# A change to a kernel

A Trainium2 kernel in raw Bass. Each change is traced through the code before it is run; then its result is given, and at the end why.

## The inputs

From the reference program:

~~~python
D_MODEL = 1024
BATCH = 1
SEQ = 512
DEPTH = 2
DEC_BATCH = 8
DEC_SEQ = 4
PAST_LEN = 4096
PAGE_SIZE = 128
MIX_WIDTH = D_MODEL
HEAD_DIM = 64
A_HEADS = 4
A_WIDTH = A_HEADS * HEAD_DIM
A_CHUNK = 128
B_GROUPS = 4
B_WIDTH = MIX_WIDTH // 4
CONV_W = 3
C_HEADS = 8
C_WIDTH = C_HEADS * HEAD_DIM
RET_CHUNK = 128
ROPE_BASE = 10000.0
D_FF = -(-8 * D_MODEL // (3 * 256)) * 256
IN_COLS = 2 * A_WIDTH + 3 * B_WIDTH + 4 * C_WIDTH
EPS = 1e-6
kernel_name = 'hybrid_gmlp_shortconv_retention_step'
_drawn_inputs = setup_inputs
def setup_inputs(seed: int = 0) -> dict:
    key = jax.random.key(seed)
    ks = jax.random.split(key, 24)
    nrm = jax.random.normal
    f32 = jnp.float32
    return {
        'x_prompt': nrm(ks[0], (BATCH, SEQ, D_MODEL), f32),
        'x_sample': nrm(ks[1], (DEC_BATCH, DEC_SEQ, D_MODEL), f32),
        'state_ret': nrm(ks[2], (DEPTH, DEC_BATCH, C_HEADS, HEAD_DIM, HEAD_DIM), f32),
        'state_conv': nrm(ks[3], (DEPTH, DEC_BATCH, CONV_W - 1, B_WIDTH), f32),
        'w_in': nrm(ks[4], (DEPTH, D_MODEL, IN_COLS), f32) * D_MODEL ** -0.5,
        'w_out': nrm(ks[5], (DEPTH, MIX_WIDTH, D_MODEL), f32) * MIX_WIDTH ** -0.5,
        'w_s': nrm(ks[6], (DEPTH, A_HEADS, A_CHUNK, A_CHUNK), f32) * A_CHUNK ** -0.5,
        'b_s': 1.0 + 0.1 * nrm(ks[7], (DEPTH, A_HEADS, A_CHUNK), f32),
        'ln_g': 1.0 + 0.05 * nrm(ks[8], (DEPTH, A_WIDTH), f32),
        'ln_b': 0.02 * nrm(ks[9], (DEPTH, A_WIDTH), f32),
        'conv_w': nrm(ks[10], (DEPTH, CONV_W, B_WIDTH), f32) * CONV_W ** -0.5,
        'g_pre_mix': 1.0 + 0.05 * nrm(ks[11], (DEPTH, D_MODEL), f32),
        'g_post_mix': 1.0 + 0.05 * nrm(ks[12], (DEPTH, D_MODEL), f32),
        'g_pre_ffn': 1.0 + 0.05 * nrm(ks[13], (DEPTH, D_MODEL), f32),
        'g_post_ffn': 1.0 + 0.05 * nrm(ks[14], (DEPTH, D_MODEL), f32),
        'w_gate': nrm(ks[15], (DEPTH, D_MODEL, D_FF), f32) * D_MODEL ** -0.5,
        'w_up': nrm(ks[16], (DEPTH, D_MODEL, D_FF), f32) * D_MODEL ** -0.5,
        'w_down': nrm(ks[17], (DEPTH, D_FF, D_MODEL), f32) * D_FF ** -0.5,
    }
def setup_inputs(seed=0):
    import zlib
    import numpy as np
    out = dict(_drawn_inputs(seed))
    spreads = {}
    factors = {'ln_b': 2.877}
    for name, (base, spread) in spreads.items():
        noise = np.random.default_rng([zlib.crc32(name.encode()), seed]).standard_normal(out[name].shape)
        drawn = base * np.exp(spread * noise) if base else spread * noise
        out[name] = __import__('jax').numpy.asarray(drawn.astype(out[name].dtype))
    for name, factor in factors.items():
        out[name] = (out[name] * factor).astype(out[name].dtype)
    return out
~~~

## The kernel

This version passes the check below. Parts that the changes do not touch are left out, as marked.

~~~python
from contextlib import ExitStack
import numpy as np
import concourse.bass as bass
from concourse import mybir
F32 = mybir.dt.float32
F32R = mybir.dt.float32r
ACT = mybir.ActivationFunctionType
ALU = mybir.AluOpType
P = 128
DEPTH, D, FF = 2, 1024, 2816
SEQ, DB, DS = 512, 8, 4
NS = DB * DS
T = SEQ + NS
H2 = T // 2
CH = 128
NC = SEQ // CH
HEADS, HD, AHEADS = 8, 64, 4
HP = HEADS // 2
AW = BW = 256
INC = 3328
KT = D // P
FT = FF // P
EPS = 1e-6
K01, K23, V01, V23, Q01, Q23, AV, AU, BB, BC, BX, G01, G23 = range(13)
WIN_COLUMNS = [7, 8, 9, 10, 5, 6, 1, 0, 2, 3, 4, 11, 12]
N_WIN = 2 * len(WIN_COLUMNS)
N_WOUT = 8
N_FFN = 4 * (FF // 256)
DOWN = [(pair, sum(ks[:i]), nk)
        for pair, ks in enumerate(3 * [[4, 4, 4, 4, 4, 2]] + [[2, 2, 2, 2, 4, 4, 4, 2]])
        for i, nk in enumerate(ks)]
DOWN_TAIL = 3
N_DOWN = len(DOWN)
OUT0, FFN0, DOWN0 = N_WIN, N_WIN + N_WOUT, N_WIN + N_WOUT + N_FFN
UNITS = DOWN0 + N_DOWN
RING = 4
USES = [sum(1 for u in range(UNITS) if u % RING == s) for s in range(RING)]
LEAD = 2
TASKS_AFTER = {
# ... lines 40 to 45 left out
TASK = {name: n + 1 for n, name in enumerate(t for ts in TASKS_AFTER.values() for t in ts)}
OUT_ORDER = [(0, 0), (1, 0), (0, 1), (1, 1), (2, 0), (2, 1), (3, 0), (3, 1)]
OUTPUTS = [(0, 0), (0, 1), (1, 0), (1, 1), (2, 0), (3, 0), (NC, 0), (2, 1), (3, 1), (NC, 1)]
BY_SCALAR, BY_VECTOR = [0, 1, 2, 3, 4, 5, 6, 8], [7, 9]
OUT_LAST = {2: 0, 3: 1, 5: 2, 7: 3}
G_PRE_MIX, G_POST_MIX, G_PRE_FFN, G_POST_FFN, CONV = 0, 8, 16, 24, 32
NPRM = 38
C_ID, C_BLK, C_CDEC, C_CDECS, C_KDEC, C_KDECS, C_BMASK, C_REP, C_SEL = 0, 128, 256, 260, 264, 272, 280, 288, 320
N_CONST = 576
T_DM, T_DMS, T_COS, T_SIN, T_QD, T_QDS, T_TRIL, T_TRILS = 0, 1024, 1280, 1824, 2368, 2880, 2912, 3040
N_TAB = 3072
def tables():
# ... lines 58 to 64 left out
    for hp in range(HP):
# ... lines 66 to 73 left out
    for hp in range(2):
# ... lines 75 to 87 left out
    pos = np.concatenate([np.arange(SEQ), np.tile(4096 + np.arange(DS), DB)]).astype(f)
# ... lines 89 to 92 left out
    for hp in range(HP):
# ... lines 94 to 100 left out
def by_parity(h):
    return 4 * (h % 2) + h // 2
class Signal:
    def __init__(self, sem, per_layer):
        self.sem, self.per, self.n = sem, per_layer, 0
    def at(self, layer, n):
        return layer * self.per + n
VEC_OWN = 37
class Own(Signal):
    def mark(self, ins):
        ins.then_inc(self.sem, 1)
        self.n += 1
        return self.n
def build(nc, x_prompt, x_sample, state_ret, state_conv, w_in, w_out, w_s, b_s, ln_g, ln_b, conv_w,
# ... lines 115 to 117 left out
    with ctx:
        at = [(nc.sbuf_base + 31) // 32 * 32]
        def sb(name, shape, dt=F32, where=None):
            size = 4 * int(np.prod(shape[1:]))
            if where is None:
                where = at[0]
                at[0] += (size + 31) // 32 * 32
            buf = nc.alloc_sbuf_tensor_at(name, shape, dt, offset=where)
            place[name] = where
            return buf
        place = {}
        cst = sb("cst", [P, N_CONST])
# ... lines 130 to 139 left out
        E = [sb(f"evac{i}", [P, 2, T]) for i in range(2)]
# ... lines 141 to 151 left out
        tab = sb("tab", [P, N_TAB])
        v_tok = sb("v_tok", [P, NC + 1, 512])
        k_tok = sb("k_tok", [P, NC + 1, 512])
        qo = sb("qo", [P, HP, T])
# ... lines 156 to 159 left out
        qds = sb("qds", [P, HP, 2, DB, DS])
        probs = sb("probs", [P, 2, HEADS, CH])
        ws_in = sb("ws_in", [P, AHEADS, CH], F32, place["probs"])
        vexp = sb("vexp", [NS, 4, DB, HD], F32, place["probs"])
# ... lines 164 to 178 left out
        st_s = sb("st_s", [P, HP, DB, HD])
# ... lines 180 to 184 left out
        probs_s = sb("probs_s", [NS, HEADS, NS], F32, place["ln"])
# ... lines 186 to 192 left out
        ps = ctx.enter_context(nc.psum_tensor("ps", [P, 8, 512], F32))
        def sem(name):
            return ctx.enter_context(nc.semaphore(name))
        def signal(name, per=0):
            return Signal(sem(name), per)
# ... lines 198 to 234 left out
        mix_pe = signal("mix_pe", len(TASK))
# ... lines 236 to 239 left out
        probs_made, q_decayed, state_made = signal("probs_made", 5), signal("q_decayed", 4), signal("state_made", 4)
# ... lines 241 to 245 left out
        z_made, z_last_made, z_rows_made = signal("z_made", 1), signal("z_last_made", 1), signal("z_rows_made", 1)
        b_made = signal("b_made", 1)
        ab_hi_made, ab_lo_made = signal("ab_hi_made", 2), signal("ab_lo_made", 2)
        values_spread, sample_state = signal("values_spread", 2), signal("sample_state", 4)
# ... lines 250 to 254 left out
        def cols(half):
            return slice(H2 * half, H2 * half + H2)
        def bank_pair(group, half):
            return ps[:, 4 * group + 2 * half:4 * group + 2 * half + 2, 0:H2]
        def load_chunk(eng, c):
            src = x_prompt[0, P * c:P * c + P, :] if c < NC else x_sample.rearrange("b t d -> (b t) d")
            eng.dma_start(xrow[0:rows_of(c), c, :], src).then_inc(x_landed[c], 16)
        def rows_out(eng, n, copy, done):
            c, kq = OUTPUTS[n]
            eng.wait_ge(final_turned, n + 1)
            copy(xrow[0:rows_of(c), c, 512 * kq:512 * kq + 512], ps[0:rows_of(c), output_bank(n), :]).then_inc(done, 1)
        def output_bank(n):
            return [0, 1, 4, 5, 2, 3, 6, 7][n % 8]
        def rows_of(c):
            return P if c < NC else NS
        def square_room(half, pair):
            if pair == 0:
                return acc[:, :, cols(half)]
            e, h = [((1, 0), (0, 0), (1, 1)), ((0, 1), (1, 0), (0, 0))][half][pair - 1]
            return E[e][:, :, cols(h)]
        def alone(eng):
            eng.sem_inc(waits_carried, 1)
        def pair_done(eng, layer, half, done, n, pos, more=0):
            if half == 0:
                eng.wait_ge(done.sem, done.at(layer, n))
            else:
                eng.wait_ge(w_used[pos % RING], USES[pos % RING] * layer + pos // RING + more + 2)
        def over(ap, shape):
            return ap.to_broadcast(shape)
        @block.sync
        def _(sp):
            def load(layer, pos, more, src, nk=4):
                s = pos % RING
                sp.wait_ge(w_used[s], USES[s] * layer + pos // RING + more + 1)
                alone(sp)
                sp.dma_start(w_raw[s][:, 0:nk, :], src).then_inc(w_landed[s], 16)
            def part(w, layer, k0, nk, c0):
                rows = w[bass.ds(layer, 1), P * k0:P * (k0 + nk), bass.ds(c0, 256)]
                return rows.rearrange("o (k p) c -> p (o k) c", p=P)
            sp.dma_start(cst[:], const).then_inc(const_landed, 16)
            for c in (1, 3, NC):
                load_chunk(sp, c)
# ... lines 297 to 317 left out
        def _(pool):
# ... lines 319 to 322 left out
            with pool.Fori(0, DEPTH) as l:
# ... lines 324 to 327 left out
                def table_in(dst, src):
                    pool.dma_start(dst, src).then_inc(tables_landed.sem, 16)
# ... lines 330 to 339 left out
                def store(dst, src):
                    pool.dma_start(dst, src).then_inc(stored.sem, 16)
                pool.wait_ge(vn_made.sem, vn_made.at(l, 2))
                alone(pool)
                store(chunkv_sample[one].rearrange("o b t h d -> (o b t) (h d)"), vn[0:NS, NC, :])
                pool.wait_ge(z_rows_made.sem, z_rows_made.at(l, 1))
                alone(pool)
                store(conv_prompt[one].rearrange("o b w c -> (o b w) c"), z_rows[0:2, :])
# ... lines 348 to 351 left out
                for r in range(2):
                    pool.wait_ge(sample_state.sem, sample_state.at(l, 2 * r + 2))
                    alone(pool)
                    for hp in range(2 * r, 2 * r + 2):
# ... lines 356 to 361 left out
        def _(pe):
# ... lines 363 to 387 left out
            def unit(layer, pos, more, ks, source, group, first, last, done=None, before_half=lambda half: None):
                for half in range(2):
                    before_half(half)
                    unit_half(layer, pos, more, ks, source, group, half, first, last, done)
            def from_h(k):
                return h_hi[:, k, :], h_lo[:, k, :]
            def from_mix(k):
                if k < 2:
                    return ab_hi[:, k, :], a_lo[:, k, :]
                if k < 4:
                    return ab_hi[:, k, :], b_lo[:, k - 2, :]
                return c_hi[:, k - 4, :], c_lo[:, k - 4, :]
            def from_f(k):
                return f_hi[:, k, :], f_lo[:, k, :]
            def sum_squares(layer, squares, n, sums, bank, half):
                pe.wait_ge(squares.sem, squares.at(layer, n))
                for ct in range(2):
                    mm = pe.matmul(ps[:, bank, 0:H2], ones[:], acc[:, ct, cols(half)],
                                   start=(ct == 0), stop=(ct == 1))
                mm.then_inc(sums.sem, 1)
# ... lines 408 to 410 left out
                        def h_ready(k):
                            n = 16 * norm + 8 * half + k + 1
                            pe.wait_ge(h_hi_made.sem, h_hi_made.at(layer, n))
                            pe.wait_ge(h_lo_made.sem, h_lo_made.at(layer, n))
# ... lines 415 to 444 left out
            with pe.Fori(0, DEPTH) as l:
                task = [0]
                def task_done(ins):
                    ins.then_inc(mix_pe.sem, 1)
                    task[0] += 1
                def after(signal, n):
                    pe.wait_ge(signal.sem, signal.at(l, n))
                def setup_weights():
                    pe.wait_ge(tables_landed.sem, tables_landed.at(l, 16 * 13))
                    pe.wait_ge(win_out.sem, win_out.at(l, 4))
                    pe.matmul(ps[:, 5, 0:512], ones[0:1, :], ln_row[:].rearrange("p a c -> p (a c)"),
                              start=True, stop=True)
                    for h in range(AHEADS):
                        tr = transpose(ps[:, 4, P * h:P * h + P], ws_in[:, h, :], ident)
                    task_done(tr)
                def setup_rows():
                    after(spatial_made, 1)
                    for hp in range(2):
                        pe.matmul(ps[:, 7, CH * hp:CH * hp + CH], cst[0:AHEADS, C_SEL + P * hp:C_SEL + P * hp + P],
                                  bs_row[:], start=True, stop=True)
                        transpose(ps[:, 7, 256 + 2 * DB * hp:256 + 2 * DB * (hp + 1)],
                                  sc_in[:, P * hp:P * hp + P], ident[0:2 * DB, 0:2 * DB])
                    first = ws_t[0:DS, :, 0:DS].rearrange("p h (o t) -> p h o t", o=1)
                    task_done(pe.matmul(ps[0:NS, 6, 0:AHEADS * NS].rearrange("p (h b t) -> p h b t", h=AHEADS, t=DS),
                                        cst[0:DS, C_REP:C_REP + NS], over(first, [DS, AHEADS, DB, DS]),
                                        start=True, stop=True))
                def turn(src, bank, dst_c, rows_bank, free):
                    free()
                    for c in range(NC):
                        transpose(ps[:, bank, P * c:P * c + P], src[:, P * c:P * c + P], ident)
                    task_done(transpose(ps[0:NS, rows_bank, dst_c:dst_c + P], src[:, SEQ:T], ident))
                def turn_k(hp):
                    def free():
                        pe.wait_ge(roped.sem, roped.at(l, hp // 2 + 1))
                        after(*((k_tok_made, hp - 1) if hp >= 2 else (setup_read, 1)))
                    turn(kT[:, hp, :], 4 + hp % 2, P * hp, 6, free)
                def turn_v(hp):
                    def free():
                        pe.wait_ge(win_out.sem, win_out.at(l, 2 * (V01 + hp // 2) + 2))
                        if hp >= 2:
                            after(v_tok_made, hp - 1)
                        else:
                            after(k_tok_made, hp + 3)
                    turn(E[(V01 + hp // 2) % 2][:, hp % 2, :], 4 + hp % 2, P * hp, 7, free)
                def turn_av():
                    pe.wait_ge(win_out.sem, win_out.at(l, 2 * AV + 2))
                    after(v_tok_made, 5)
                    after(k_tok_made, 5)
                    for c in range(NC):
                        for ct in range(2):
                            tr = transpose(ps[:, 6 + c // 2, 256 * (c % 2) + P * ct:256 * (c % 2) + P * ct + P],
                                           E[AV % 2][:, ct, P * c:P * c + P], ident)
                    task_done(tr)
                def turn_av_s():
                    after(probs_made, 1)
                    for ct in range(2):
                        tr = transpose(ps[0:NS, 4, P * ct:P * ct + P], E[AV % 2][:, ct, SEQ:T], ident)
                    task_done(tr)
                def scores(c):
                    for h in range(HEADS):
                        rows = slice(HD * (h % 2), HD * (h % 2) + HD)
                        mm = pe.matmul(ps[:, 4 + h % 2, P * (h // 2):P * (h // 2) + P],
                                       kT[rows, h // 2, P * c:P * c + P], qo[rows, h // 2, P * c:P * c + P],
                                       start=True, stop=True)
                    return mm
                def attend(c):
# ... lines 511 to 526 left out
                    for h in range(HEADS):
                        rows = slice(HD * (h % 2), HD * (h % 2) + HD)
                        mm = pe.matmul(ps[rows, 7, HD * (h // 2):HD * (h // 2) + HD],
                                       k_tok[:, c, HD * h:HD * h + HD], v_tok[:, c, HD * h:HD * h + HD],
                                       start=True, stop=True)
                    return mm
                def norm_o(c):
                    n = HP * CH if c < NC else HP * NS
                    after(o_squared, c + 1)
                    after(state_made, min(c + 1, NC))
                    if c == NC:
                        after(o_rooted, NC)
                    task_done(pe.matmul(ps[:, 7, 0:n], cst[:, C_BLK:C_BLK + P],
                                        rn[:, c % 2].rearrange("p q i -> p (q i)")[:, 0:n], start=True, stop=True))
                def scores_s():
                    for h in range(HEADS):
                        rows = slice(HD * (h % 2), HD * (h % 2) + HD)
                        mm = pe.matmul(ps[0:NS, 4 + h % 2, NS * (h // 2):NS * (h // 2) + NS], kT[rows, h // 2, SEQ:T],
                                       qo[rows, h // 2, SEQ:T], start=True, stop=True)
                    return mm
                def attend_s():
                    after(probs_made, 5)
                    after(o_made, 4)
                    for hp in range(HP):
                        out = ps[0:HD, 6, 2 * NS * hp:2 * NS * hp + 2 * NS]
                        for e in range(2):
                            h = 2 * hp + e
                            pe.matmul(out[:, NS * e:NS * e + NS], v_tok[0:NS, NC, HD * h:HD * h + HD],
                                      probs_s[:, by_parity(h), :], start=(h == 0), stop=False,
                                      skip_group_check=True)
                        across = out.rearrange("p (e b t) -> p e b t", e=2, b=DB)
                        for b in range(DB):
                            pe.matmul(across[:, :, b, :], st_s[:, hp, b, :], qds[:, hp, :, b, :],
                                      start=False, stop=(b == DB - 1), skip_group_check=True)
                    after(z_last_made, 1)
                    after(probs_made, 5)
                    for ct in range(2):
                        tr = transpose(ps[0:2 + 2 * DB, 5, P * ct:P * ct + P], z_last[:, ct, :], ident)
                    task_done(tr)
                def state_s(r, banks):
                    after(values_spread, r + 1)
                    for i, hp in enumerate((2 * r, 2 * r + 1)):
                        for e in range(2):
                            h = 2 * hp + e
                            mm = pe.matmul(ps[HD * e:HD * e + HD, banks[i], 0:512],
                                           k_tok[0:NS, NC, HD * h:HD * h + HD],
                                           vexp[:, 2 * i + e].rearrange("p b e -> p (b e)"),
                                           start=True, stop=True)
                    task_done(mm)
                def mix_tokens():
                    after(probs_made, 2)
                    after(vn_made, 2)
                    for h in range(AHEADS):
                        for c in range(NC):
                            mm = pe.matmul(ps[HD * (h % 2):HD * (h % 2) + HD, 4 + h // 2, P * c:P * c + P],
                                           vn[:, c, HD * h:HD * h + HD], ws_t[:, h, :], start=True, stop=True)
                    task_done(mm)
                def mix_tokens_s():
                    after(probs_made, 3)
                    alone(pe)
                    for h in range(AHEADS):
                        mm = pe.matmul(ps[HD * (h % 2):HD * (h % 2) + HD, 4, NS * (h // 2):NS * (h // 2) + NS],
                                       vn[0:NS, NC, HD * h:HD * h + HD], ws_s[:, h, :], start=True, stop=True)
                    task_done(mm)
                def first_scores():
                    pe.wait_ge(roped.sem, roped.at(l, 4))
                    after(v_tok_made, 4)
                    task_done(scores(0))
# ... lines 595 to 622 left out
                    def before(half, u=u, pair=pair, kh=kh):
                        if kh == 0:
                            pe.wait_ge(win_out.sem, win_out.at(l, 2 * (pair - 1) + half + 1) if pair > 2
                                       else win_out.at(l, half + 1))
# ... lines 627 to 635 left out
                    def before(half, pair=pair, kh=kh):
                        if kh == 0:
                            pe.wait_ge(y_made.sem, y_made.at(l, 2 * (2 * pair + half) + 2))
# ... lines 639 to 651 left out
                def post_sums(norm, half):
                    sum_squares(l, post_acc, 6 * norm + 5 + half, post_sum, 2 + half, half)
# ... lines 654 to 660 left out
                def ffn_pair(j):
                    for i, (done, out) in enumerate(((gate_done, gate_out), (up_done, up_out))):
                        for kh in range(2):
                            def before(half, kh=kh, out=out):
                                if kh == 0:
                                    pe.wait_ge(out.sem, out.at(l, j * 2 + half + 1))
                            unit(l, FFN0 + 2 * i + kh, j, range(4 * kh, 4 * kh + 4), from_h, i,
                                 kh == 0, kh == 1, done if kh else None, before)
# ... lines 669 to 706 left out
        def _(act):
# ... lines 708 to 715 left out
            def split(layer, pos, more=0, nk=4):
                s = pos % RING
                act.wait_ge(w_landed[s], (USES[s] * layer + pos // RING + more + 1) * 16)
                act.activation(w_hi[s][:, 0:nk, :], w_raw[s][:, 0:nk, :], ACT.Copy).then_inc(w_hi_made[s], 1)
# ... lines 720 to 726 left out
            with act.Fori(0, DEPTH) as l:
                def after(signal, n):
                    act.wait_ge(signal.sem, signal.at(l, n))
# ... lines 730 to 742 left out
                def root_table():
                    act.activation(spare[:], eps[:], ACT.Sqrt)
                def pre_root_half(norm, half):
                    act.wait_ge(pre_sum.sem, pre_sum.at(l, 2 * norm + half + 1))
                    act.activation(r_pre[:, 0, cols(half)], ps[:, 6 - 6 * half, 0:H2], ACT.Sqrt,
                                   bias=eps[:, 0:1], scale=1.0 / D).then_inc(pre_root.sem, 1)
# ... lines 749 to 762 left out
                def post_root_half(norm, half):
                    act.wait_ge(post_sum.sem, post_sum.at(l, 2 * norm + half + 1))
                    act.activation(r_post[:, 0, cols(half)], ps[:, 2 + half, 0:H2], ACT.Sqrt,
                                   bias=eps[:, 0:1], scale=1.0 / D).then_inc(post_root.sem, 1)
# ... lines 767 to 775 left out
                def swap(pair, n):
                    act.wait_ge(win_out.sem, win_out.at(l, 2 * pair + 2))
                    if n:
                        act.wait_ge(roped.sem, roped.at(l, n))
                    for qd_ in range(4):
                        to = 32 * (qd_ ^ 1)
                        ins = act.activation(acc[to:to + 32], E[pair % 2][32 * qd_:32 * qd_ + 32], ACT.Copy)
                    ins.then_inc(swapped.sem, 1)
                def v_tok_out(hp):
                    after(mix_pe, TASK[f"turn_v{hp}"])
                    act.activation(v_tok[:, 0:NC, P * hp:P * hp + P],
                                   ps[:, 4 + hp % 2, :].rearrange("p (c f) -> p c f", c=NC), ACT.Copy)\
                       .then_inc(v_tok_made.sem, 1)
                    if hp == HP - 1:
                        act.activation(v_tok[0:NS, NC, :], ps[0:NS, 7, :], ACT.Copy).then_inc(v_tok_made.sem, 1)
                def o_out(c):
                    after(mix_pe, TASK[f"chunk{c}" if c < NC else "attend_s"])
# ... lines 793 to 810 left out
                    if c:
                        after(q_decayed, c)
                    act.activation(qo[:, :, CH * c:CH * c + m], o, ACT.Copy).then_inc(o_made.sem, 1)
                def o_root(c):
                    after(mix_pe, TASK[f"norm_o{c}"])
                    n = HP * (CH if c < NC else NS)
                    act.activation(rn[:, c % 2].rearrange("p q i -> p (q i)")[:, 0:n], ps[:, 7, 0:n], ACT.Sqrt,
                                   bias=eps[:, 0:1]).then_inc(o_rooted.sem, 1)
                def ln_root(m, chunks, n):
                    after(ln_stats, n)
                    act.activation(rstd[0:m, chunks], mv[0:m, chunks, 1], ACT.Sqrt, bias=eps[0:m, 0:1])\
                       .then_inc(ln_rooted.sem, 1)
# ... lines 823 to 865 left out
                for i in range(2):
                    after(c_made, i + 1)
                    act.activation(c_hi[:, 2 * i:2 * i + 2, :], qo[:, 2 * i:2 * i + 2, :], ACT.Copy).then_inc(c_hi_made.sem, 1)
                for n in range(N_WOUT):
                    split(l, OUT0 + n + LEAD)
# ... lines 871 to 919 left out
        def _(vec):
            vec.sem_inc(gate_out.sem, 2)
            vec.sem_inc(up_out.sem, 2)
            def split(layer, pos, more=0, nk=4):
                s = pos % RING
                vec.wait_ge(w_hi_made[s], USES[s] * layer + pos // RING + more + 1)
                vec.tensor_tensor(w_lo[s][:, 0:nk, :], w_raw[s][:, 0:nk, :], w_hi[s][:, 0:nk, :], ALU.subtract)\
                   .then_inc(w_lo_made[s], 1)
# ... lines 928 to 939 left out
            def recip_post(layer, n, y_tiles, half):
                vec.wait_ge(post_root.sem, post_root.at(layer, n) + 2)
                vec.reciprocal(r_post[:, 0, cols(half)], r_post[:, 0, cols(half)]).then_inc(r_post_made.sem, 1)
                vec.wait_ge(r_post_made.sem, r_post_made.at(layer, n + 1))
                vec.wait_ge(y_made.sem, y_made.at(layer, y_tiles) + 8)
            def update(layer, half, pair):
                yy = y[:, 2 * pair:2 * pair + 2, cols(half)]
                xx = x[:, 2 * pair:2 * pair + 2, cols(half)]
                ins = vec.tensor_tensor(yy, yy, over(r_post[:, :, cols(half)], [P, 2, H2]), ALU.mult)
                vec.wait_ge(vec_own.sem, vec_own.at(layer, vec_own.mark(ins)))
                vec.tensor_tensor(xx, xx, yy, ALU.add).then_inc(x_updated.sem, 1)
            with vec.Fori(0, DEPTH) as l:
                vec_own.n = 0
                def after(signal, n):
                    vec.wait_ge(signal.sem, signal.at(l, n))
                def then(ins):
                    after(vec_own, vec_own.mark(ins))
                def low_tiles(norm, gain, half, pair):
                    for k in (2 * pair, 2 * pair + 1):
                        vec.wait_ge(h_hi_made.sem, h_hi_made.at(l, 16 * norm + 8 * half + k + 1))
                        vec.scalar_tensor_tensor(h_lo[:, k, cols(half)], x[:, k, cols(half)],
                                                 prm[:, gain + k:gain + k + 1], h_hi[:, k, cols(half)],
                                                 ALU.mult, ALU.subtract).then_inc(h_lo_made.sem, 1)
                def add_squares(norm, half):
                    for pair in range(1, 4):
                        n = 6 * norm + 3 * half + pair
                        vec.wait_ge(pre_sq.sem, pre_sq.at(l, 8 * norm + 4 * half + pair + 1))
                        if pair > 1:
                            vec.wait_ge(pre_acc.sem, pre_acc.at(l, n - 1))
                        vec.tensor_tensor(acc[:, :, cols(half)], acc[:, :, cols(half)],
                                          square_room(half, pair), ALU.add).then_inc(pre_acc.sem, 1)
                def recip_pre(norm, half):
                    vec.wait_ge(pre_root.sem, pre_root.at(l, 2 * norm + half + 1))
                    vec.reciprocal(r_pre[:, 0, cols(half)], r_pre[:, 0, cols(half)]).then_inc(r_pre_made.sem, 1)
                    vec.wait_ge(r_pre_made.sem, r_pre_made.at(l, 2 * norm + half + 1))
                def scaled_out(dst, group, half, out, done, n, pos, more=0):
                    pair_done(vec, l, half, done, n, pos, more)
                    vec.tensor_tensor(dst[:, :, cols(half)], bank_pair(group, half),
                                      over(r_pre[:, :, cols(half)], [P, 2, H2]), ALU.mult).then_inc(out.sem, 1)
                def post_add(norm, pair, half):
                    n = 6 * norm + 2 * (pair - 1) + half
                    vec.wait_ge(post_sq.sem, post_sq.at(l, 8 * norm + 2 * pair + half + 1))
                    if pair > 1:
                        vec.wait_ge(post_acc.sem, post_acc.at(l, n - 1))
                    vec.tensor_tensor(acc[:, :, cols(half)], acc[:, :, cols(half)], E[0][:, :, cols(half)],
                                      ALU.add).then_inc(post_acc.sem, 1)
                split(l, 0)
                vec.wait_ge(prm_turned, 2)
# ... lines 988 to 1006 left out
                def rope(pair, n, dst):
                    hp = 2 * (n % 2)
                    cos = over(tab[:, T_COS:T_COS + T].rearrange("p (o t) -> p o t", o=1), [P, 2, T])
                    sin = over(tab[:, T_SIN:T_SIN + T].rearrange("p (o t) -> p o t", o=1), [P, 2, T])
                    out = dst[:, hp:hp + 2, :]
                    vec.tensor_tensor(out, E[pair % 2][:], cos, ALU.mult)
                    vec.wait_ge(swapped.sem, swapped.at(l, n + 1))
                    then(vec.tensor_tensor(acc[:], acc[:], sin, ALU.mult))
                    vec.tensor_tensor(out, out, acc[:], ALU.add).then_inc(roped.sem, 1)
                def k_tok_out(hp):
                    after(mix_pe, TASK[f"turn_k{hp}"])
# ... lines 1018 to 1024 left out
                    if hp == HP - 1:
                        vec.tensor_tensor(
                            k_tok[0:NS, NC, :].rearrange("p (h d) -> p h d", h=HEADS),
                            ps[0:NS, 6, :].rearrange("p (h d) -> p h d", h=HEADS),
                            over(cst[0:NS, C_KDECS:C_KDECS + HEADS].rearrange("p (h o) -> p h o", o=1),
                                 [NS, HEADS, HD]), ALU.mult).then_inc(k_tok_made.sem, 1)
                def probs_out(c):
                    after(mix_pe, TASK[f"chunk{c - 1}" if c else "scores0"])
                    vec.tensor_tensor(probs[:, c % 2].rearrange("p h i -> p (h i)"),
                                           ps[:, 4:6, :].rearrange("p b i -> p (b i)"),
                                           tab[:, T_DM:T_DM + 1024], ALU.mult).then_inc(probs_made.sem, 1)
                def q_decay(c):
                    qdec = tab[:, T_QD:T_QD + HP * CH].rearrange("p (q i) -> p q i", q=HP)
                    vec.tensor_tensor(qd[:], qo[:, :, P * c:P * c + P], qdec, ALU.mult).then_inc(q_decayed.sem, 1)
                def state_out(c):
                    upd = ps[:, 7, 0:HP * HD].rearrange("p (q e) -> p q e", q=HP)
                    if c == 0:
                        vec.tensor_copy(st_p[:], upd).then_inc(state_made.sem, 1)
                        return
                    dec = over(cst[:, C_CDEC:C_CDEC + HP].rearrange("p (q o) -> p q o", o=1), [P, HP, HD])
                    then(vec.tensor_tensor(st_p[:], st_p[:], dec, ALU.mult))
                    vec.tensor_tensor(st_p[:], st_p[:], upd, ALU.add).then_inc(state_made.sem, 1)
                def o_norm(c):
                    m = CH if c < NC else NS
                    r = rn[:, c % 2].rearrange("p q i -> p (q i)")[:, 0:HP * m]
                    oo = qo[:, :, CH * c:CH * c + m]
                    after(o_rooted, c + 1)
                    then(vec.reciprocal(r, r))
                    vec.tensor_tensor(oo, oo, r.rearrange("p (q i) -> p q i", q=HP), ALU.mult)\
                       .then_inc(o_normed.sem, 1)
                def norm_stats(chunks, src, m, n):
                    for c in chunks:
                        ins = vec.bn_stats(bn[0:m, c, :], src(c))
                    n_own = vec_own.mark(ins)
                    after(vec_own, n_own)
                    alone(vec)
                    for c in chunks:
                        ins = vec.bn_aggr(mv[0:m, c, :], bn[0:m, c, :])
                    ins.then_inc(ln_stats.sem, 1)
                def norm_rows(chunks, src, m, n):
                    part = slice(chunks[0], chunks[-1] + 1)
                    after(ln_rooted, n)
                    then(vec.reciprocal(rstd[0:m, part], rstd[0:m, part]))
                    for c in chunks:
                        ins = vec.tensor_scalar(vn[0:m, c, :], src(c), mv[0:m, c, 0:1], rstd[0:m, c:c + 1],
                                                ALU.subtract, ALU.mult)
                    ins.then_inc(vn_read.sem, 1)
                    after(vn_read, n)
                    shape = [m, len(chunks), AW]
                    then(vec.tensor_tensor(vn[0:m, part, :], vn[0:m, part, :], over(ln[0:m, 0:1, :], shape), ALU.mult))
                    vec.tensor_tensor(vn[0:m, part, :], vn[0:m, part, :], over(ln[0:m, 1:2, :], shape), ALU.add)\
                       .then_inc(vn_made.sem, 1)
                prompt_rows = (range(NC), lambda c: ps[:, 6 + c // 2, 256 * (c % 2):256 * (c % 2) + 256], P, 1)
                sample_rows = (range(NC, NC + 1), lambda c: ps[0:NS, 4, 0:AW], NS, 2)
                for u in range(2, N_WIN):
                    pair, kh = u // 2, u % 2
                    if u == 3:
                        recip_pre(0, 1)
                        scaled_out(E[K01], 0, 1, win_out, win_done, 1, 1)
                    split(l, u + LEAD)
                    if u == 2:
                        recip_pre(0, 0)
                        scaled_out(E[K01], 0, 0, win_out, win_done, 1, 1)
                    if u == 3:
                        for half in range(2):
                            scaled_out(E[K23], 1, half, win_out, win_done, 2, 3)
                        vec.wait_ge(win_out.sem, win_out.at(l, 4))
                        vec.wait_ge(tables_landed.sem, tables_landed.at(l, 16 * 13))
                    elif kh:
                        if pair in (V01, V23):
                            vec.wait_ge(swapped.sem, swapped.at(l, pair - V01 + 1))
                        if pair in (Q01, Q23):
                            after(mix_pe, TASK["turn_v1" if pair == Q01 else "turn_v3"])
                        if pair == AV:
                            vec.wait_ge(swapped.sem, swapped.at(l, 3))
                        if pair == BC:
                            vec.wait_ge(swapped.sem, swapped.at(l, 4))
                        if pair == BX:
                            after(mix_pe, TASK["turn_av_s"])
                        dst = {AU: a_u, BB: b_b}.get(pair, E[pair % 2])
                        for half in range(2):
                            scaled_out(dst, 0, half, win_out, win_done, pair + 1, 2 * pair + 1)
                        vec.wait_ge(win_out.sem, win_out.at(l, 2 * pair + 2))
                    if u == 4:
                        rope(K01, 0, kT)
                        vec.wait_ge(z_zeroed.sem, z_zeroed.at(l, 1))
                        after(mix_pe, TASK["setup_weights"])
                        vec.tensor_tensor(ws_t[:], ps[:, 4, :].rearrange("p (h i) -> p h i", h=AHEADS),
                                          over(tab[:, T_TRIL:T_TRIL + P].rearrange("p (o i) -> p o i", o=1),
                                               [P, AHEADS, CH]), ALU.mult).then_inc(spatial_made.sem, 1)
                        vec.tensor_copy(ln[:].rearrange("p a c -> p (a c)"), ps[:, 5, :])
                    if u == 5:
                        after(mix_pe, TASK["setup_rows"])
                        vec.tensor_copy(bs[:].rearrange("p a c -> p (a c)"), ps[:, 7, 0:256])
                        for ct in range(2):
                            vec.tensor_copy(z_s[:, ct, :, 0:2],
                                            ps[:, 7, 256 + 2 * DB * ct:256 + 2 * DB * (ct + 1)]
                                            .rearrange("p (b w) -> p b w", w=2))
                        vec.tensor_tensor(ws_s[:], ps[0:NS, 6, 0:NS * AHEADS].rearrange("p (h i) -> p h i", h=AHEADS),
                                          over(tab[0:NS, T_TRILS:T_TRILS + NS].rearrange("p (o i) -> p o i", o=1),
                                               [NS, AHEADS, NS]), ALU.mult).then_inc(setup_read.sem, 1)
                        after(setup_read, 1)
                        rope(K23, 1, kT)
                    if kh and pair in (Q01, Q23):
                        rope(pair, pair - Q01 + 2, qo)
                    for hp in range(HP):
                        if f"turn_k{hp}" in TASKS_AFTER.get(u, []):
# ... lines 1132 to 1134 left out
                    if u == 14:
                        after(mix_pe, TASK["turn_av"])
                        norm_stats(*prompt_rows)
                    if u == 15:
                        norm_rows(*prompt_rows)
                        after(mix_pe, TASK["turn_av_s"])
                        norm_stats(*sample_rows)
                        norm_rows(*sample_rows)
                    if u in (16, 18, 20):
                        c = (u - 16) // 2
                        probs_out(c + 1)
                        q_decay(c + 1)
                        state_out(c)
                    if u in (17, 19, 21, 23):
                        o_norm((u - 17) // 2)
                    if u == 17:
                        after(mix_pe, TASK["mix_tokens"])
                        mixed = ps[:, 4:6, :].rearrange("p h (c i) -> p h c i", c=NC)
                        for hp in range(2):
                            ins = vec.tensor_tensor(E[1][:, hp, 0:SEQ].rearrange("p (c i) -> p c i", c=NC),
                                                    mixed[:, hp], over(bs[:, hp:hp + 1, :], [P, NC, CH]), ALU.add)
                        ins.then_inc(mixed_read.sem, 1)
                        after(mixed_read, 1)
                        vec.tensor_tensor(a_u[:, :, 0:SEQ], a_u[:, :, 0:SEQ], E[1][:, :, 0:SEQ], ALU.mult).then_inc(a_made.sem, 1)
                    if u == 19:
                        after(mix_pe, TASK["mix_tokens_s"])
                        for hp in range(2):
                            ins = vec.tensor_tensor(E[0][:, hp, 0:NS].rearrange("p (b t) -> p b t", t=DS),
                                                    ps[:, 4, NS * hp:NS * hp + NS].rearrange("p (b t) -> p b t", t=DS),
                                                    over(bs[:, hp:hp + 1, 0:DS], [P, DB, DS]), ALU.add)
                        ins.then_inc(mixed_read.sem, 1)
                        after(mixed_read, 2)
                        vec.tensor_tensor(a_u[:, :, SEQ:T], a_u[:, :, SEQ:T], E[0][:, :, 0:NS], ALU.mult).then_inc(a_made.sem, 1)
                    if u == 21:
                        zi = [E[BC % 2], E[BX % 2]]
                        vec.tensor_tensor(z_p[:, :, 2:], zi[0][:, :, 0:SEQ], zi[1][:, :, 0:SEQ], ALU.mult)
                        for ct in range(2):
                            ins = vec.tensor_tensor(z_s[:, ct, :, 2:],
                                                    zi[0][:, ct, SEQ:T].rearrange("p (b t) -> p b t", t=DS),
                                                    zi[1][:, ct, SEQ:T].rearrange("p (b t) -> p b t", t=DS), ALU.mult)
                        ins.then_inc(z_made.sem, 1)
                        after(z_made, 1)
                        out = E[BC % 2]
                        for tap in range(3):
                            for ct in range(2):
                                w = prm[:, CONV + 2 * tap + ct:CONV + 2 * tap + ct + 1]
                                pairs = ((out[:, ct, 0:SEQ], z_p[:, ct, tap:tap + SEQ]),
                                         (out[:, ct, SEQ:T].rearrange("p (b t) -> p b t", t=DS),
                                          z_s[:, ct, :, tap:tap + DS]))
                                for o, z in pairs:
                                    if tap == 0:
                                        ins = vec.tensor_scalar(o, z, w, None, ALU.mult)
                                    else:
                                        ins = vec.scalar_tensor_tensor(o, z, w, o, ALU.mult, ALU.add)
                            then(ins)
                        vec.tensor_tensor(b_b[:], b_b[:], out[:], ALU.mult).then_inc(b_made.sem, 1)
                        after(ab_hi_made, 1)
                        vec.tensor_tensor(a_lo[:], a_u[:], ab_hi[:, 0:2, :], ALU.subtract).then_inc(ab_lo_made.sem, 1)
                        for hp in range(HP):
                            qdec = tab[:, T_QDS + 2 * DS * hp:T_QDS + 2 * DS * (hp + 1)]
                            q = qo[:, hp, SEQ:T].rearrange("p (o b t) -> p o b t", o=1, t=DS)
                            ins = vec.tensor_tensor(qds[:, hp], over(q, [P, 2, DB, DS]),
                                                    over(qdec.rearrange("p (e o t) -> p e o t", e=2, o=1), [P, 2, DB, DS]),
                                                    ALU.mult)
                        ins.then_inc(q_decayed.sem, 1)
                    if u == 22:
                        after(mix_pe, TASK["chunk3"])
                        state_out(3)
                        vec.tensor_tensor(probs_s[:].rearrange("p (e q) i -> p e (q i)", e=2), ps[0:NS, 4:6, 0:HP * NS],
                                          tab[0:NS, T_DMS:T_DMS + 256].rearrange("p (e r) -> p e r", e=2), ALU.mult).then_inc(probs_made.sem, 1)
                    def expand(r):
                        for i in range(4):
                            h = 4 * r + i
                            v = v_tok[0:NS, NC, HD * h:HD * h + HD].rearrange("p (o e) -> p o e", o=1)
                            m = cst[0:NS, C_BMASK:C_BMASK + DB].rearrange("p (b o) -> p b o", o=1)
                            ins = vec.tensor_tensor(vexp[:, i], over(v, [NS, DB, HD]), over(m, [NS, DB, HD]), ALU.mult)
                        ins.then_inc(values_spread.sem, 1)
                    def state_s_out(r, banks):
                        for i, hp in enumerate((2 * r, 2 * r + 1)):
                            ins = vec.scalar_tensor_tensor(
                                st_s[:, hp].rearrange("p b e -> p (b e)"), st_s[:, hp].rearrange("p b e -> p (b e)"),
                                cst[:, C_CDECS + hp:C_CDECS + hp + 1], ps[:, banks[i], 0:512], ALU.mult, ALU.add)
                            ins.then_inc(sample_state.sem, 1)
                    if u == 23:
                        after(mix_pe, TASK["attend_s"])
                        vec.tensor_copy(z_rows[:], ps[0:2 + 2 * DB, 5, 0:BW]).then_inc(z_rows_made.sem, 1)
                        expand(0)
                        after(ab_hi_made, 2)
                        vec.tensor_tensor(b_lo[:], b_b[:], ab_hi[:, 2:4, :], ALU.subtract).then_inc(ab_lo_made.sem, 1)
                    if u == 24:
                        o_norm(NC)
                        after(mix_pe, TASK["state_s0"])
                        expand(1)
                        state_s_out(0, (4, 5))
                    if u == 25:
                        after(mix_pe, TASK["state_s1"])
                        state_s_out(1, (6, 7))
                for i in range(2):
                    after(silu_g, i + 1)
                    oo = qo[:, 2 * i:2 * i + 2, :]
                    vec.tensor_tensor(oo, oo, sg[:, 2 * i:2 * i + 2, :], ALU.mult).then_inc(c_made.sem, 1)
                for i in range(2):
                    after(c_hi_made, i + 1)
                    vec.tensor_tensor(c_lo[:, 2 * i:2 * i + 2, :], qo[:, 2 * i:2 * i + 2, :],
                                      c_hi[:, 2 * i:2 * i + 2, :], ALU.subtract).then_inc(c_lo_made.sem, 1)
                for n in range(N_WOUT):
# ... lines 1241 to 1259 left out
                def ffn_pair(j, first):
# ... lines 1261 to 1274 left out
                    for half in range(2):
# ... lines 1276 to 1278 left out
                        vec.tensor_tensor(acc[:, :, cols(half)], acc[:, :, cols(half)], E[1][:, :, cols(half)],
                                          ALU.mult).then_inc(f_made.sem, 1)
                    for half in range(2):
                        vec.wait_ge(f_hi_made.sem, f_hi_made.at(l, j * 2 + half + 1))
# ... lines 1283 to 1312 left out
_INS = ["x_prompt", "x_sample", "state_ret", "state_conv", "w_in", "w_out", "w_s", "b_s", "ln_g", "ln_b", "conv_w",
        "g_pre_mix", "g_post_mix", "g_pre_ffn", "g_post_ffn", "w_gate", "w_up", "w_down"]
_OUTS = [(1, SEQ, D), (DB, DS, D), (DEPTH, 1, HEADS, HD, HD), (DEPTH, DB, HEADS, HD, HD),
         (DEPTH, 1, 2, BW), (DEPTH, DB, 2, BW), (DEPTH, DB, DS, AHEADS, HD)]
def kernel(**inputs):
# ... lines 1318 to 1323 left out
    for name, a in named.items():
        arrays[f"in_{name}"] = a
        args.append(nc.dram_tensor(f"in_{name}", a.shape, mybir.dt.from_np(a.dtype), kind="ExternalInput").ap())
    for i, shape in enumerate(_OUTS):
        args.append(nc.dram_tensor(f"out_{i}", shape, F32, kind="ExternalOutput").ap())
# ... lines 1329 to 1332 left out
~~~

## The check

Each version is built for the chip and then run in the instruction-level simulator with its race detector on. The run must end, and the outputs must be finite and agree with the reference within bounds. A version can fail by a data race, a semaphore race, a deadlock, NaN or inf, wrong values, a read of memory that it has not written, or a refusal by the build. The simulator fills memory that was never written with NaN and refuses most reads of bytes that still belong to an earlier tile.

## Change 1, to the kernel above

~~~diff
--- before.py
+++ after.py
@@ -1074,6 +1074,19 @@
                     then(vec.tensor_tensor(vn[0:m, part, :], vn[0:m, part, :], over(ln[0:m, 0:1, :], shape), ALU.mult))
                     vec.tensor_tensor(vn[0:m, part, :], vn[0:m, part, :], over(ln[0:m, 1:2, :], shape), ALU.add)\
                        .then_inc(vn_made.sem, 1)
+                def expand(r):
+                    for i in range(4):
+                        h = 4 * r + i
+                        v = v_tok[0:NS, NC, HD * h:HD * h + HD].rearrange("p (o e) -> p o e", o=1)
+                        m = cst[0:NS, C_BMASK:C_BMASK + DB].rearrange("p (b o) -> p b o", o=1)
+                        ins = vec.tensor_tensor(vexp[:, i], over(v, [NS, DB, HD]), over(m, [NS, DB, HD]), ALU.mult)
+                    ins.then_inc(values_spread.sem, 1)
+                def state_s_out(r, banks):
+                    for i, hp in enumerate((2 * r, 2 * r + 1)):
+                        ins = vec.scalar_tensor_tensor(
+                            st_s[:, hp].rearrange("p b e -> p (b e)"), st_s[:, hp].rearrange("p b e -> p (b e)"),
+                            cst[:, C_CDECS + hp:C_CDECS + hp + 1], ps[:, banks[i], 0:512], ALU.mult, ALU.add)
+                        ins.then_inc(sample_state.sem, 1)
                 prompt_rows = (range(NC), lambda c: ps[:, 6 + c // 2, 256 * (c % 2):256 * (c % 2) + 256], P, 1)
                 sample_rows = (range(NC, NC + 1), lambda c: ps[0:NS, 4, 0:AW], NS, 2)
                 for u in range(2, N_WIN):
@@ -1101,6 +1114,8 @@
                             vec.wait_ge(swapped.sem, swapped.at(l, 4))
                         if pair == BX:
                             after(mix_pe, TASK["turn_av_s"])
+                        if pair == G01:
+                            after(b_made, 1)
                         dst = {AU: a_u, BB: b_b}.get(pair, E[pair % 2])
                         for half in range(2):
                             scaled_out(dst, 0, half, win_out, win_done, pair + 1, 2 * pair + 1)
@@ -1173,6 +1188,19 @@
                                                     zi[0][:, ct, SEQ:T].rearrange("p (b t) -> p b t", t=DS),
                                                     zi[1][:, ct, SEQ:T].rearrange("p (b t) -> p b t", t=DS), ALU.mult)
                         ins.then_inc(z_made.sem, 1)
+                        for hp in range(HP):
+                            qdec = tab[:, T_QDS + 2 * DS * hp:T_QDS + 2 * DS * (hp + 1)]
+                            q = qo[:, hp, SEQ:T].rearrange("p (o b t) -> p o b t", o=1, t=DS)
+                            ins = vec.tensor_tensor(qds[:, hp], over(q, [P, 2, DB, DS]),
+                                                    over(qdec.rearrange("p (e o t) -> p e o t", e=2, o=1), [P, 2, DB, DS]),
+                                                    ALU.mult)
+                        ins.then_inc(q_decayed.sem, 1)
+                    if u == 22:
+                        after(mix_pe, TASK["chunk3"])
+                        state_out(3)
+                        vec.tensor_tensor(probs_s[:].rearrange("p (e q) i -> p e (q i)", e=2), ps[0:NS, 4:6, 0:HP * NS],
+                                          tab[0:NS, T_DMS:T_DMS + 256].rearrange("p (e r) -> p e r", e=2), ALU.mult).then_inc(probs_made.sem, 1)
+                        expand(0)
                         after(z_made, 1)
                         out = E[BC % 2]
                         for tap in range(3):
@@ -1190,35 +1218,9 @@
                         vec.tensor_tensor(b_b[:], b_b[:], out[:], ALU.mult).then_inc(b_made.sem, 1)
                         after(ab_hi_made, 1)
                         vec.tensor_tensor(a_lo[:], a_u[:], ab_hi[:, 0:2, :], ALU.subtract).then_inc(ab_lo_made.sem, 1)
-                        for hp in range(HP):
-                            qdec = tab[:, T_QDS + 2 * DS * hp:T_QDS + 2 * DS * (hp + 1)]
-                            q = qo[:, hp, SEQ:T].rearrange("p (o b t) -> p o b t", o=1, t=DS)
-                            ins = vec.tensor_tensor(qds[:, hp], over(q, [P, 2, DB, DS]),
-                                                    over(qdec.rearrange("p (e o t) -> p e o t", e=2, o=1), [P, 2, DB, DS]),
-                                                    ALU.mult)
-                        ins.then_inc(q_decayed.sem, 1)
-                    if u == 22:
-                        after(mix_pe, TASK["chunk3"])
-                        state_out(3)
-                        vec.tensor_tensor(probs_s[:].rearrange("p (e q) i -> p e (q i)", e=2), ps[0:NS, 4:6, 0:HP * NS],
-                                          tab[0:NS, T_DMS:T_DMS + 256].rearrange("p (e r) -> p e r", e=2), ALU.mult).then_inc(probs_made.sem, 1)
-                    def expand(r):
-                        for i in range(4):
-                            h = 4 * r + i
-                            v = v_tok[0:NS, NC, HD * h:HD * h + HD].rearrange("p (o e) -> p o e", o=1)
-                            m = cst[0:NS, C_BMASK:C_BMASK + DB].rearrange("p (b o) -> p b o", o=1)
-                            ins = vec.tensor_tensor(vexp[:, i], over(v, [NS, DB, HD]), over(m, [NS, DB, HD]), ALU.mult)
-                        ins.then_inc(values_spread.sem, 1)
-                    def state_s_out(r, banks):
-                        for i, hp in enumerate((2 * r, 2 * r + 1)):
-                            ins = vec.scalar_tensor_tensor(
-                                st_s[:, hp].rearrange("p b e -> p (b e)"), st_s[:, hp].rearrange("p b e -> p (b e)"),
-                                cst[:, C_CDECS + hp:C_CDECS + hp + 1], ps[:, banks[i], 0:512], ALU.mult, ALU.add)
-                            ins.then_inc(sample_state.sem, 1)
                     if u == 23:
                         after(mix_pe, TASK["attend_s"])
                         vec.tensor_copy(z_rows[:], ps[0:2 + 2 * DB, 5, 0:BW]).then_inc(z_rows_made.sem, 1)
-                        expand(0)
                         after(ab_hi_made, 2)
                         vec.tensor_tensor(b_lo[:], b_b[:], ab_hi[:, 2:4, :], ALU.subtract).then_inc(ab_lo_made.sem, 1)
                     if u == 24:
~~~

### Trace

1. Hunks in the diff's order.
 - Hunk 1: `expand` and `state_s_out` are now defined before the `u` loop. They touch `vexp`, `v_tok`, `st_s`, PSUM banks through `banks`, and the semaphores `values_spread` and `sample_state`.
 - Hunk 2: for `pair == G01` (pair 11, u=23), `after(b_made, 1)` is added before `scaled_out` into E[1].
 - Hunk 3: the `qds` loop and its `q_decayed` increment move ahead of the convolution, still in u=21. The u=22 block (`state_out(3)`, `probs_s`) now also holds `expand(0)`, the convolution, `b_b` and `a_lo`.
 - Hunk 4: the old copies are removed, and `expand(0)` leaves u=23, where it stood behind the copy into `z_rows`.

2. Definitions. The bodies of `expand` and `state_s_out` are unchanged. Both use only `vec`, `after`-free code and module constants, so defining them earlier alters no name. `expand(0)` now runs at u=22, `expand(1)` still at u=24. `values_spread` counts 1 then 2 per layer, as in `signal("values_spread", 2)`. Closed.

3. Does delaying the convolution let E be overwritten? `zi = [E[BC % 2], E[BX % 2]]` is E[1], E[0] (pairs 9 and 10). The product into `z_p` and `z_s` stays in u=21. The convolution's `out = E[BC % 2]` is E[1]; `out` is assigned inside the moved block, so the name exists. At u=22 `kh` is 0, so no `scaled_out` runs. At u=23 pair 11 writes E[1]. Its new wait `after(b_made, 1)` is met by the `b_b` multiply, the last reader of `out`, which was issued at u=22. E[0] is next written at u=25. Closed by the new wait.

4. Is the convolution's input complete? `after(z_made, 1)` moved along with it; `z_made` is incremented by the last `z_s` product. The wait for `ab_hi_made` 1 also moved with `a_lo`. The taps still carry `then(ins)`: three marks, and `state_out(3)` still makes one. The order of those marks changes, but `vec_own.n` is counted as the program is written, so each wait names its own mark and the layer total stays the same. Closed.

5. `qds` earlier. It reads `qo[:, hp, SEQ:T]` and `tab`, neither of which the convolution writes. `q_decayed` gets 1, 2, 3 from `q_decay(1..3)` at u=16, 18, 20, then 4 here. `o_out(4)` waits `after(q_decayed, c)` with c=4 before overwriting those columns, so the read is still protected. `attend_s` on PE reads `qds` after `probs_made` 5, which follows `qds` in Vector order with completed writes. Closed.

6. Does `expand(0)` at u=22 overwrite live `probs`? `vexp` holds 4*8*64*4 = 8192 bytes per partition and `probs` 2*8*128*4 = 8192, so the whole of `probs` is covered on the first 32 partitions. The last prompt readers are in chunk 3. The block begins with `after(mix_pe, TASK["chunk3"])`. The body of `attend` is partly left out, yet `o_out` takes chunk 3's output under the same task, and PE matmuls complete in program order, as the Trainium skill's page "TensorE: Matmul & The Clock Gate" states. `attend_s` reads `probs_s`, whose place is "ln". The `vexp` write is safe.

7. Is there a new circular wait? Vector now reaches `b_made` only after chunk 3. ScalarE's position for its `b_made` wait is left out, so that line cannot be settled on the printed code. The printed Vector chain puts `ab_hi_made` 2 at u=23, after `b_made`, and `ab_hi_made` 1 was already awaited before chunk 3 in the passing version. No printed line closes a cycle.

8. What did the removed position of `expand(0)` order? Old u=23, in issue order:
 - `after(mix_pe, TASK["attend_s"])`
 - `vec.tensor_copy(z_rows[:], ps[0:2 + 2 * DB, 5, 0:BW])`
 - `expand(0)`, whose fourth instruction increments `values_spread` to 1.
 PE's `state_s(0, ...)` begins with `after(values_spread, r + 1)`, that is 1. Its output is `ps[HD * e:HD * e + HD, banks[i], 0:512]`. The PE call with its banks is in left-out lines, but Vector consumes that result with `state_s_out(0, (4, 5))`, so r=0 produces banks 4 and 5. Bank 5 on partitions 0-17, columns 0-255 is exactly what the `z_rows` copy reads. Formerly the increment followed the copy on the strict-FIFO Vector queue, so PE could not write bank 5 before the read.

9. With the change, `values_spread` reaches 1 at u=22. Layer 0 in numbers: `probs_made` reaches 5, `expand(0)` gives `values_spread` 1, then the convolution runs. On PE, `attend_s` transposes `z_last` into bank 5 and raises its task. Vector's copy waits for that task. `state_s(0)` follows on PE with its only printed wait, for 1, already met. Does another wait order the copy ahead of it?

10. Candidates on PE between `attend_s` and `state_s0`:
 - `norm_o(4)` waits `o_squared` 5, `state_made` 4 and `o_rooted` 4. `state_made` 4 comes from u=22; the other two come from ScalarE, whose printed `o_out` wait is for `attend_s` itself and `q_decayed` 4. None of these printed waits follows the copy.
 - Unit 24's `before` waits `win_out` at 2*11+half+1 = 23 and 24. Both increments come from `scaled_out` at Vector u=23, ahead of the copy in that trip.
 - Unit 25's weights come from `split(l, u + LEAD)` at u=23, also ahead of the copy.
 - `split(26)` at u=24 is behind the copy, but it serves the first output unit. `TASKS_AFTER` is left out; Vector's waits for `state_s0` at u=24 and `state_s1` at u=25 place both tasks with the input units.
 - `z_rows_made` is awaited, in printed code, only by the Pool store.

 So nothing printed orders the copy's read of bank 5 before `state_s(0)`'s write to it.

11. Could same-bank access be serialised by the chip? The Trainium skill's page "PSUM — Partial Sum Buffer" states that TensorE writing and VectorE reading one bank and quadrant at once is a collision, neither arbitrated nor stalled. Here the bytes overlap as well: heads on partitions 0-63 meet rows 0-17. The reader could also take state data into `z_rows`, which feeds the convolution state stores.

12. Other effects of the earlier signal. Bank 4: `probs_s` reads it before `expand(0)` in Vector order, so `values_spread` 1 still covers that. Banks 6 and 7 for r=1 depend on `expand(1)` at u=24, which still follows `o_norm(NC)` and `state_s0`. By then the copy is past too, so only r=0 loses its protection.

13. Weighing: the E[1] move is closed by `after(b_made, 1)` and the `vexp` alias by chunk 3's task. The release of bank 5, formerly carried by `values_spread` 1, is lost. The forecast is a data race in PSUM bank 5 between the `z_rows` copy and `state_s(0)`, which the race detector should report before any comparison of values. The remaining doubt lies in the left-out task placement.

Verdict before the run: it fails with a data race (chance of passing: 8 in 100).

### Result

The version failed with a data race.

~~~text
PsumBankConflict: PSUM bank conflict (core 0): PE WRITE(ps) and the earlier DVE READ(ps) both use PSUM bank 5, partitions 0-31, and nothing orders them: the earlier instruction is DVE instruction #194 and engine PE is only synchronized with DVE instructions through #191.
Prior Instruction I-6110 : DVE TensorCopy wait:S[mix_pe]>=R[DVE_tmp_6107] out=[dt.float32@z_rows_108_set:[[256, 18], [1, 256]]] in=[dt.float32@ps_set+2560:[[4096, 18], [1, 256]]]  update:S[z_rows_made]++1
Current Instruction I-2605 :  PE Matmult out=[dt.float32@ps_set+2560:[[4096, 64], [1, 512]]] in=[dt.float32@vexp_90_set+1024:[[2048, 32], [1, 512]], dt.float32@k_tok_81_set+2176:[[2560, 32], [1, 64]]] start_tensor_calc=True stop_tensor_calc=True tile_size=(32, 64) tile_position=(0, 0) 
~~~

## Trying a fix

Steps 8 to 10 found it. The message's DVE #194, `TensorCopy` updating `z_rows_made`, is the bank 5 read; its Matmult on `vexp` is `state_s(0)`. PE is synchronized only through #191. PE must await `z_rows_made` 1, which leaves the early `expand(0)` in place.

~~~diff
--- before.py
+++ after.py
@@ -566,4 +566,5 @@
                 def state_s(r, banks):
                     after(values_spread, r + 1)
+                    after(z_rows_made, 1)
                     for i, hp in enumerate((2 * r, 2 * r + 1)):
                         for e in range(2):
~~~

The copy's completion now precedes `state_s(0)`, at the point in Vector's order just before the old `expand(0)`. The copy needs only `attend_s`, already issued on PE, so the old wait graph returns and no cycle is added; for r=1 the wait is already met. The count is 1 per layer, all increments from Vector. The remaining risk is a fault in later left-out lines or layer 1 that the abort hid. Chance of passing: 87 in 100.

The patched version passed the check.

The pass confirms in the simulator that the new wait orders the pair; the version was not run on a chip. The patch cures the fault and keeps the moves, but `state_s(0)` still cannot start before the copy; for r=1 the wait is redundant. "The copy needs only `attend_s`" is false: Vector also waits earlier in u=23, as for `b_made` and `o_rooted` 4. "The old wait graph returns" is false: `b_made` still follows `chunk3`. "Already issued on PE" rests on the left-out `TASKS_AFTER`; the pass bears it out, since with `state_s(0)` ahead of `attend_s` the new wait would deadlock.

## Why change 1 failed

The deciding rule is the message's: two engines on one PSUM bank and quadrant need an order. Before the change, `expand(0)` raised `values_spread` behind the copy, so PE's wait for 1 covered both `vexp` and the read of bank 5. The Trainium skill's page "PSUM — Partial Sum Buffer" agrees that the hardware neither arbitrates nor stalls there, so a chip is exposed to an error and wrong data if the two overlap (not run).

The trace in hindsight. The forecast was right. Steps 8 to 10 decided it.

Step 2 is false in "Both use only `vec`, `after`-free code and module constants": `v_tok`, `cst`, `vexp`, `st_s`, `ps` and two signals are locals of `build`. Its conclusion stands, since they exist earlier.

Step 6 rested on the left-out `attend`, step 7 on left-out ScalarE lines, and step 10's task placement on the left-out `TASKS_AFTER`. The message settles the doubt on the race: nothing orders the pair. The patched version passing shows no cycle.

To carry over. When an instruction that raises a semaphore is moved ahead of other work on its engine, list the reads and writes that it now precedes. Check that each consumer waiting on that semaphore is still ordered after those that conflict with what it does next: the same bytes where either side writes, or, from another engine, the same PSUM bank and quadrant.
